# A change to a kernel

A Trainium2 kernel in Tile. Each change is traced through the code before it is run; then its result is given, and at the end why.

## The inputs

From the reference program:

~~~python
D_MODEL = 2048
BATCH = 1
SEQ = 512
DEPTH = 1
BLK = 128
WINDOW = 128
HA = 16
KV_A = 2
G_A = HA // KV_A
DH_A = 64
HB = 8
DH_B = 64
N_BUCKETS = 32
MAX_DISTANCE = 128
H_BIAS = HA + HB
MEM_LEN = 256
HC = 4
DH_C = 128
D_FF = ((8 * D_MODEL // 3 + 255) // 256) * 256
QA_W = HA * DH_A
KVA_W = KV_A * DH_A
QB_W = HB * 2 * DH_B
VB_W = HB * 2 * DH_B
SPLITS = [QA_W, KVA_W, KVA_W, QB_W, QB_W, VB_W, D_MODEL, D_MODEL]
IN_WIDTH = sum(SPLITS)
SPLIT_IDX = [int(v) for v in np.cumsum(SPLITS)[:-1]]
LN_EPS = 1e-5
kernel_name = "hybrid_swa_sink_diffattn_deepnorm_layer"
_first_inputs = setup_inputs
~~~

The reference program's inputs, by name, type and shape:

~~~text
x: float32 [1, 512, 2048]
mem: float32 [1, 256, 2048]
rel_bias_table: float32 [32, 24]
w_in: float32 [1, 2048, 8448]
sinks: float32 [1, 16]
lambda_q1: float32 [1, 64]
lambda_k1: float32 [1, 64]
lambda_q2: float32 [1, 64]
lambda_k2: float32 [1, 64]
subln_w: float32 [1, 128]
w_branch_a: float32 [1, 1024, 2048]
w_branch_b: float32 [1, 1024, 2048]
w_o: float32 [1, 2048, 2048]
ln1_g: float32 [1, 2048]
ln1_b: float32 [1, 2048]
w_cq: float32 [1, 2048, 512]
w_mem_kv: float32 [1, 2048, 1024]
w_co: float32 [1, 512, 2048]
ln2_g: float32 [1, 2048]
ln2_b: float32 [1, 2048]
w_gate_up: float32 [1, 2048, 11264]
w_down: float32 [1, 5632, 2048]
ln3_g: float32 [1, 2048]
ln3_b: float32 [1, 2048]
~~~

## The kernel

This version passes the check below. Parts that the changes do not touch are left out, as marked.

~~~python
import math
from contextlib import ExitStack
import numpy as np
import concourse.bass as bass
import concourse.tile as tile
from concourse import mybir
from concourse.masks import make_identity
from concourse._compat import with_exitstack
F32 = mybir.dt.float32
F32R = mybir.dt.float32r
AF = mybir.ActivationFunctionType
ALU = mybir.AluOpType
AX = mybir.AxisListType
P = 128
S = 512
D = 2048
NT = S // P
KD = D // P
HA, HB, HC = 16, 8, 4
FF = 5632
MEM = 256
NB = 32
EPS = 1e-5
NEG = -1e30
ALPHA = 2.0 ** 0.25
LAM_INIT = 0.8 - 0.6 * math.exp(-0.0)
U = 640
G2 = 256
HALF = (slice(0, 64), slice(64, 128))
FF_BLOCKS = (5, 5, 1)
NF = FF // 512
HK = KD // 2
HT = S // 2
C_KV = 1024
C_QB, C_KB, C_VB, C_GA, C_GB = 1280, 2304, 3328, 4352, 6400
W_IN_BLOCKS = (
# ... lines 37 to 43 left out
QUARTERS = {"11": (0, 0), "12": (0, FF), "22": (D // 2, FF), "21": (D // 2, 0)}
W_GU_BLOCKS = [
# ... lines 46 to 48 left out
def _down_blocks():
    out, k = [], 0
    for n in FF_BLOCKS:
        out += [(k * 512, n * 512, c * 512, 512) for c in range(4)]
        k += n
    return out
W_DOWN_BLOCKS = _down_blocks()
# ... lines 56 to 67 left out
        row = np.where(ok, bucket, NB)
        out[row, i, np.arange(U)] = 1.0
    return out
class Sides:
    def __init__(self):
        self.waiting, self.active, self.most = [], [], 2
    def add(self, gen):
        self.waiting.append(gen)
    def _refill(self):
        while self.waiting and len(self.active) < self.most:
            self.active.append([self.waiting.pop(0), 0.0, 0.0])
    def _step(self, a):
        try:
            a[1], a[2] = next(a[0]) or 0.0, 0.0
        except StopIteration:
            self.active.remove(a)
    def tick(self, us):
        self._refill()
        for a in self.active:
            a[2] += us
        for a in self.active:
            if a[2] >= a[1]:
                self._step(a)
                return True
        return False
    def drain(self):
        while self.waiting or self.active:
            if not self.tick(0.25):
                for a in self.active:
                    a[2] += 0.25
@with_exitstack
def layer_kernel(ctx, tc, x, xT, memT, table, onehot, w_in, sinks, lams, subw, w_a, w_b, w_o,
                 lns, lnT, w_cq, w_kv, w_co, w_gu, w_down, out):
    nc = tc.nc
    cp = ctx.enter_context(tc.tile_pool(name="const", bufs=1))
    sm = ctx.enter_context(tc.tile_pool(name="small", bufs=4))
    wst = ctx.enter_context(tc.tile_pool(name="wst", bufs=3))
    phase, side = (ctx.enter_context(ExitStack()) for _ in range(2))
    def open_pool(name, bufs, on, **kw):
        return on.enter_context(tc.tile_pool(name=name, bufs=bufs, reuse_waits="tile", **kw))
    quad = open_pool("quad", 8, phase)
    act = open_pool("act", 51, side)
    dr = ctx.enter_context(tc.tile_pool(name="dr", bufs=1, space=bass.MemoryType.DRAM))
    psp = ctx.enter_context(tc.tile_pool(name="psp", bufs=8, space=bass.MemoryType.PSUM))
    uid = [0]
    def nm(s):
        uid[0] += 1
        return f"{s}_{uid[0]}"
    def at(dt=F32, s="t", pool=None):
        pool = pool or act
        return pool.tile([P, 512], dt, tag=pool.name, name=nm(s))
    def bank(s="ps"):
        return psp.tile([P, 512], F32, tag="ps", name=nm(s))
    def small(n, s="s"):
        return sm.tile([P, n], F32, tag=f"{s}{n}", name=nm(s))
    def f32(ap):
        return ap.bitcast(F32)
    def split(h, l, src, scale=None):
        if scale is None:
            nc.scalar.copy(h, src)
            nc.vector.tensor_sub(l, src, f32(h))
        else:
            nc.scalar.mul(h, src, scale)
            nc.vector.scalar_tensor_tensor(l, src, scale, f32(h), ALU.mult, ALU.subtract)
    def dma(o, i):
        nc.sync.dma_start(o, i)
    def dma_aside(o, i):
        nc.gpsimd.dma_start(o, i)
    def bcast(dst, row):
        dma_aside(dst, row.partition_broadcast(P))
    sides = Sides()
    class Weight:
        def __init__(self, ap, blocks):
            self.ap, self.at, n = ap, {}, 0
            for key, k, g in blocks:
                self.at[key] = (n, k, g)
                n += k * g
        def chunks(self, key):
            off, k, g = self.at[key]
            kt, kc = k // P, 1024 // g
            v = self.ap[off : off + k * g].rearrange("(p k g) -> p k g", p=P, k=kt)
            return [(v[:, k0 : k0 + kc, :], kc, g) for k0 in range(0, kt, kc)]
    class Feed:
        def __init__(self, order):
            self.chunks = [c for w, key in order for c in w.chunks(key)]
            self.keys = [(w, key) for w, key in order for _ in w.chunks(key)]
            self.raw, self.parts = [], []
            self.used = 0
            self.into = {}
            self.limit = next(i for i, (w, _) in enumerate(self.keys) if w is W_dn)
        def load_to(self, n):
            n = min(n, self.limit)
            for src, kc, g in self.chunks[len(self.raw) : n]:
                t = wst.tile([P, 1024], F32, tag="raw", name=nm("raw"))
                v = t.rearrange("p (k g) -> p k g", k=kc)
                step = kc if self.raw else 1
                for k in range(0, kc, step):
                    dma(v[:, k : k + step, :], src[:, k : k + step, :])
                self.raw.append(t)
        def split_to(self, n):
            n = min(n, len(self.chunks), self.limit)
            self.load_to(n)
            while len(self.parts) < n:
                i = len(self.parts)
                _, kc, g = self.chunks[i]
                hl = self.into.get(i) or [
                    wst.tile([P, 1024], F32R, tag=s, name=nm(s)) for s in ("wh", "wl")
# ... lines 175 to 179 left out
                self.parts.append([t.rearrange("p (k g) -> p k g", k=kc) for t in hl])
        def next(self, w, key, ahead=2):
            i = self.used
            assert self.keys[i] == (w, key), (i, key, self.keys[i][1])
            self.used += 1
            self.split_to(i + 1 if i + 1 in self.into else i + 1 + ahead)
            self.load_to(len(self.parts) + 2)
            (h, l), self.parts[i] = self.parts[i], None
            return [(h[:, j, :], l[:, j, :]) for j in range(self.chunks[i][1])]
        def stream(self, w, key, ahead=2):
            k = 0
            for _ in w.chunks(key):
                for h, l in self.next(w, key, ahead):
                    yield k, h, l
                    k += 1
    def mm3(ps, ah, al, bh, bl, start, stop, **kw):
        us = bh.shape[-1] / 2400
        nc.tensor.matmul(ps, ah, bh, start=start, stop=False, **kw)
        sides.tick(us)
        nc.tensor.matmul(ps, ah, bl, start=False, stop=False, **kw)
        sides.tick(us)
        nc.tensor.matmul(ps, al, bh, start=False, stop=stop, **kw)
        sides.tick(us)
    def gemm_t(w, key, xs, before=None, ahead=2):
        ps = [bank() for _ in range(2)]
        last = len(xs) - 1
        for k, wh, wl in feed.stream(w, key, ahead):
            if before:
                before(k)
            xh, xl = xs[k]
            for i in range(2):
                c = slice(i * P, (i + 1) * P)
                mm3(ps[i], wh[:, c], wl[:, c], xh, xl, k == 0, k == last)
        return ps
    def gemm_n(w, key, xs, done, tail=1):
        ps = [bank() for _ in range(NT)]
        last = len(xs) - 1
        n = len(w.chunks(key))
        k0 = 0
        def part(t, k, wh, wl):
            c = slice(t * P, (t + 1) * P)
            mm3(ps[t], xs[k][0][:, c], xs[k][1][:, c], wh, wl, k == 0, k == last)
        for _ in range(n - tail):
            for wh, wl in feed.next(w, key):
                for t in range(NT):
                    part(t, k0, wh, wl)
                k0 += 1
        rest = [hl for i in range(tail) for hl in feed.next(w, key, 2 - i)]
        for t in range(NT):
            for i, (wh, wl) in enumerate(rest):
                part(t, k0 + i, wh, wl)
            done(t, ps[t])
# ... lines 232 to 237 left out
    W_co = Weight(w_co, [(i, 512, 512) for i in range(4)])
# ... lines 239 to 256 left out
    feed = Feed(order())
    ident = cp.tile([P, P], F32, name="ident")
    make_identity(nc, ident)
    def new_quads(s):
        return [
            (quad.tile([P, 4, S], F32R, tag="quad", name=nm(s + "h")),
             quad.tile([P, 4, S], F32R, tag="quad", name=nm(s + "l")))
            for _ in range(4)
        ]
    def kslices(quads):
        return [(h[:, i, :], l[:, i, :]) for h, l in quads for i in range(4)]
    xs = kslices(new_quads("x"))
    xraw = []
    def x_load(n):
        while len(xraw) < min(n, KD):
            k = len(xraw)
            t = at(s="xraw")
            dma(t, xT[k * P : (k + 1) * P, :])
            xraw.append(t)
    def x_split(k):
        x_load(k + 6)
        if k < KD:
            split(*xs[k], xraw[k])
# ... lines 280 to 285 left out
    tab = cp.tile([NB + 1, HA + HB], F32, name="tab")
    nc.vector.memset(tab[NB : NB + 1, :], NEG)
    dma_aside(tab[:NB, :], table)
    rv_d = dr.tile([HA + HB, U], F32, name="rv_d")
    rep_d = dr.tile([HA + HB, P, U], F32, name="rep_d")
    ohs = []
    for i, u0, un in ((0, 256, 384), (1, 0, 320), (1, 320, 320)):
        ohs.append(at(s="oh"))
        dma_aside(ohs[-1][: NB + 1, :un], onehot[:, i, u0 : u0 + un])
    def make_rows():
        yield 4.0
        for oh, n0, n, u0, un in ((ohs[0], 0, HA, 256, 384), (ohs[1], HA, HB, 0, 320),
                                  (ohs[2], HA, HB, 320, 320)):
            rp = bank("rp")
            nc.tensor.matmul(rp[:n, :un], tab[:, n0 : n0 + n], oh[: NB + 1, :un],
                             start=True, stop=True)
            rv = at(s="rv")
            nc.vector.tensor_copy(rv[:n, :un], rp[:n, :un])
            dma_aside(rv_d[n0 : n0 + n, u0 : u0 + un], rv[:n, :un])
            yield
        for h0, h1, u0 in ((0, 4, 256), (4, 16, 256), (16, 24, 0)):
            dma_aside(rep_d[h0:h1, :, u0:],
                      rv_d[h0:h1, u0:].unsqueeze(1).broadcast_to([h1 - h0, P, U - u0]))
    sides.add(make_rows())
    def toeplitz(dst, head, j0, n):
        base = rep_d[head, 0:1, 0:1]
        src = bass.AP(base.tensor, base.offset + 127 + j0, [[U - 1, P], [1, n]])
        dma_aside(dst, src)
    sink = cp.tile([P, HA], F32, name="sink")
    bcast(sink, sinks)
    lt = cp.tile([P, 256], F32, name="lt")
    bcast(lt, lams)
    sub_w = cp.tile([P, 1], F32, name="sub_w")
    dma_aside(sub_w, subw.rearrange("(p o) -> p o", o=1))
    ln_gb = cp.tile([P, 6, KD], F32, name="ln_gb")
    dma_aside(ln_gb, lnT)
    mhalf = cp.tile([P, 4], F32, name="mhalf")
    nc.vector.memset(mhalf, -0.5)
    ps = gemm_t(W_in, C_KV, xs, before=lambda k: x_split(k + 2))
    kd = [[at(F32R, "kd") for _ in range(2)] for _ in range(2)]
    kh, kl = at(F32R, "kh"), at(F32R, "kl")
    split(kh, kl, ps[0])
    for g in range(2):
        for half in (g, 1 - g):
            for i, part in enumerate((kh, kl)):
                dma_aside(kd[g][i][HALF[half], :], part[HALF[g], :])
# ... lines 332 to 334 left out
    def make_va():
        vp = bank("vp")
        for t in range(NT):
            nc.tensor.transpose(vp[:, t * P : (t + 1) * P], vat[:, t * P : (t + 1) * P], ident)
            yield
        v4 = vp.rearrange("p (k g d) -> p k g d", k=NT, g=2)
        for g in range(2):
            src = v4[:, :, g, :].unsqueeze(2).broadcast_to([P, NT, 2, 64])
            split(*(t.rearrange("p (k r d) -> p k r d", k=NT, r=2) for t in vd[g]), src)
    sides.add(make_va())
    def rsqrt(dst, src, scale):
        n = dst.shape[-1]
        t = small(4, "rs")
        nc.vector.tensor_scalar(t[:, :n], src, scale, EPS, ALU.mult, ALU.add)
        nc.gpsimd.tensor_tensor(dst, t[:, :n], mhalf[:, :n], ALU.pow)
    def stacked(ps):
        h, l = at(F32R, "qh"), at(F32R, "ql")
        split(h, l, ps, 0.125)
        q = [at(F32R, "q2") for _ in range(2)]
        for s in range(2):
            dma_aside(q[s][HALF[s], :], h[HALF[s], :])
            dma_aside(q[s][HALF[1 - s], :], l[HALF[s], :])
        return q
    def scores2(ps, q, k, kl):
        nc.tensor.matmul(ps, q, k, start=True, stop=False)
        yield
        nc.tensor.matmul(ps, q, kl, start=False, stop=True)
        yield
    def cols(i, n=1):
        return slice(i * P, (i + n) * P)
    oa = [None] * 8
# ... lines 366 to 426 left out
        o_ps = [bank("o"), bank("o")]
        o4 = [o.rearrange("p (s n q) -> p s n q", s=2, n=2) for o in o_ps]
        for i, kb, src, dst, first, last in (
            (0, 0, slice(0, 2), slice(0, 2), True, False),
            (0, 1, 0, 1, False, True),
            (1, 1, 1, 0, True, False),
            (1, 2, slice(0, 2), slice(0, 2), False, False),
            (1, 3, 0, 1, False, True),
# ... lines 435 to 447 left out
    negsink = cp.tile([P, HA], F32, name="negsink")
# ... lines 449 to 451 left out
    lsum = cp.tile([P, 4], F32, name="lsum")
# ... lines 453 to 457 left out
    neglam = cp.tile([P, 1], F32, name="neglam")
    nc.vector.tensor_sub(neglam, lsum[:, 3:4], lsum[:, 2:3])
    nc.vector.tensor_scalar_add(neglam, neglam, -LAM_INIT)
    for gi in range(4):
        ps = gemm_t(W_in, G2 * gi, xs)
        for i in range(2):
            sides.add(attn_a(2 * gi + i, stacked(ps[i])))
    def load_vb(half):
        vb = [at(s="vb") for _ in range(NT)]
        gemm_n(W_in, C_VB + 512 * half, xs, lambda t, ps: nc.scalar.copy(vb[t], ps))
        return vb
    obT = [None] * HB
    def attn_b(h, q, kh, kl, vb):
        bias = at(s="biasb")
        toeplitz(bias, HA + h, 0, 512)
        yield 18.0
        o_ps = None
# ... lines 475 to 532 left out
    for hp in range(4):
        if hp % 2 == 0:
            vb = load_vb(hp // 2)
        for h in (2 * hp, 2 * hp + 1):
# ... lines 537 to 545 left out
            sides.add(attn_b(h, q, kh, kl2, vb))
    def gated(c0, w, srcs, first):
        hl = None
        for i in range(8):
# ... lines 550 to 576 left out
    class Norm:
        def __init__(self, i, z):
            self.i, self.z = i, z
            self.st = [cp.tile([P, 4, 6], F32, tag=f"st{t}", name=nm("st")) for t in range(NT)]
            self.rows, self.mv, self.scaled = {}, [None] * NT, set()
        def row(self, which, c, t=None):
            if (which, c) not in self.rows:
                t = at(s="lnrow") if t is None else t
                i = 2 * self.i + which
                bcast(t, lns[i : i + 1, c * 512 : (c + 1) * 512])
                self.rows[which, c] = t
            return self.rows[which, c]
        def stats(self, t, c):
            nc.vector.bn_stats(self.st[t][:, c, :], self.z[t][c])
        def moments(self, t):
            mv = small(4, f"mv{t}")
            nc.vector.bn_aggr(mv[:, 0:2], self.st[t].rearrange("p c s -> p (c s)"))
            neg = small(1, f"neg{t}")
            nc.vector.tensor_scalar_mul(neg, mv[:, 0:1], -1.0)
            rsqrt(mv[:, 2:3], mv[:, 1:2], 1.0)
            nc.gpsimd.tensor_mul(mv[:, 3:4], neg, mv[:, 2:3])
            self.mv[t] = mv
        def scale(self, t, c, into=None):
            if (t, c) in self.scaled:
                return
            self.scaled.add((t, c))
            old, mv = self.z[t][c], self.mv[t]
            z = self.z[t][c] = old if into is None else into
            nc.scalar.activation(z, old, AF.Identity, bias=mv[:, 3:4], scale=mv[:, 2:3])
            nc.vector.tensor_mul(z, z, self.row(0, c))
        def transposed(self, parts):
            b = ln_gb[:, 2 * self.i + 1, :]
            for k in range(KD):
                if k % 4 == 0:
                    for t in range(NT):
                        self.scale(t, k // 4)
                tp = bank("hT")
                for t in range(NT):
                    nc.tensor.transpose(tp[:, cols(t)], self.z[t][k // 4][:, cols(k % 4)], ident)
                    yield
                h, l = parts[k]
                nc.scalar.activation(h, tp, AF.Identity, bias=b[:, k : k + 1])
                nc.vector.scalar_tensor_tensor(l, tp, b[:, k : k + 1], f32(h), ALU.add,
                                               ALU.subtract)
        def add_bias(self):
            for c in range(4):
                for t in range(NT):
                    z = self.z[t][c]
                    nc.vector.tensor_add(z, z, self.row(1, c))
    side.close()
    act = open_pool("act1", 35, phase)
    rows_pool = open_pool("rows", 4, side, side="right")
    zp = open_pool("zp", 16, side, side="right")
    z = [[None] * 4 for _ in range(NT)]
    ln1 = Norm(0, z)
    for c in range(4):
        for t in range(NT):
            z[t][c] = at(s="z", pool=zp)
            dma_aside(z[t][c], x[cols(t), c * 512 : (c + 1) * 512])
        ln1.row(0, c)
        def done(t, ps, c=c):
            nc.vector.scalar_tensor_tensor(z[t][c], z[t][c], ALPHA, ps, ALU.mult, ALU.add)
            ln1.stats(t, c)
            if c == 3:
                ln1.moments(t)
        gemm_n(W_o, c, mix, done)
    ms = []
    for k in range(0, KD, 2):
        raw, mh, ml = at(s="mraw"), at(F32R, "mh"), at(F32R, "ml")
        dma_aside(raw.rearrange("p (k m) -> p k m", k=2),
                  memT[k * P : (k + 2) * P, :].rearrange("(k p) m -> p k m", p=P))
        split(mh, ml, raw)
        ms += [(mh[:, i * MEM : (i + 1) * MEM], ml[:, i * MEM : (i + 1) * MEM]) for i in range(2)]
    h1s = kslices(new_quads("h1"))
    sides.add(ln1.transposed(h1s))
    def mem_gemm(i):
        ps = [bank("kv") for _ in range(2)]
        for k, wh, wl in feed.stream(W_kv, i):
            for t in range(2):
                mm3(ps[t], ms[k][0][:, cols(t)], ms[k][1][:, cols(t)], wh, wl, k == 0,
                    k == KD - 1)
        return ps
    km = []
    for ps in mem_gemm(0):
        km.append(at(s="km"))
# ... lines 662 to 664 left out
    def make_kc():
        yield 1.5
        for i in range(2):
            tp = bank("kT")
            for j in range(2):
                for t in range(2):
                    nc.tensor.transpose(tp[:, cols(2 * j + t)], km[t][:, cols(2 * i + j)], ident)
                    yield
            split(*kc[i], tp)
    sides.add(make_kc())
    pcT = [None] * HC
    def attn_c(h, qt):
# ... lines 677 to 679 left out
        for t2 in range(2):
# ... lines 681 to 700 left out
        for t2 in range(2):
# ... lines 702 to 707 left out
            for kb in range(2):
                split(*(part[:, cols(2 * t2, 2)] for part in pTs[kb]), tp[:, cols(2 * kb, 2)])
        pcT[h] = pTs
    for qi in range(2):
        ps = gemm_t(W_cq, qi, h1s)
        for j in range(2):
            qt = at(F32R, "qh"), at(F32R, "ql")
            split(*qt, ps[j], 128.0 ** -0.5)
            sides.add(attn_c(2 * qi + j, qt))
    vc = []
    for ps in mem_gemm(1):
        vc.append((at(F32R, "vch"), at(F32R, "vcl")))
        split(*vc[-1], ps)
    sides.drain()
    oc = []
    for h in range(HC):
        o_ps = bank("oc")
        for kb in range(2):
            mm3(o_ps, *(part[:, cols(h)] for part in vc[kb]), *pcT[h][kb], kb == 0, kb == 1)
        oc.append((at(F32R, "och"), at(F32R, "ocl")))
        split(*oc[h], o_ps)
    ln1.add_bias()
    ln2 = Norm(1, z)
    for c in range(4):
        ln2.row(0, c, at(s="lnrow", pool=rows_pool))
        def done(t, ps, c=c):
            nc.vector.scalar_tensor_tensor(z[t][c], z[t][c], ALPHA, ps, ALU.mult, ALU.add)
            ln2.stats(t, c)
            if c == 3:
                ln2.moments(t)
        gemm_n(W_co, c, oc, done, tail=2)
    phase.close()
    rp = open_pool("rp", 13, phase)
    def rt(s):
        return rp.tile([P, 1024], F32, tag="rp", name=nm(s))
    def z_tiles():
        both = [[rt("z") for _ in range(2)] for _ in range(NT)]
        return [[both[t][c % 2][:, (c // 2) * 512 : (c // 2) * 512 + 512] for c in range(4)]
                for t in range(NT)]
    zs = z_tiles()
    for c in (0, 2, 1, 3):
        for t in range(NT):
            ln2.scale(t, c, zs[t][c])
    z = zs
    side.close()
    sp = open_pool("sp", 14, phase)
    gp = open_pool("gp", 6, side, side="right")
    def st(s, dt=F32R):
        return sp.tile([P, 2048], dt, tag="sp", name=nm(s))
    OPS = ("a11", "s1", "s2n", "s4", "s3", "a12", "a22")
    s_hl = {op: [st(op).rearrange("p (k q) -> p k q", k=HK) for _ in range(2)] for op in OPS}
    def token_operands(j):
        b = ln_gb[:, 2 * ln2.i + 1, :]
        halves = []
        for half in range(2):
            raw = rt("sraw")
            r4 = raw.rearrange("p (h k q) -> p h k q", h=2, k=2)
            for i in range(2):
                k = 2 * j + i + half * HK
                tp = bank("hT")
                for t in range(NT):
                    nc.tensor.transpose(tp[:, cols(t)], z[t][k // 4][:, cols(k % 4)], ident)
                nc.scalar.activation(r4[:, :, i, :], tp.rearrange("p (h q) -> p h q", h=2),
                                     AF.Identity, bias=b[:, k : k + 1])
            halves.append([raw[:, :512], raw[:, 512:]])
        (a11, a21), (a12, a22) = halves
        x, y = rt("ssum"), rt("ssum")
        s1, s2n, s4, s3 = x[:, :512], x[:, 512:], y[:, :512], y[:, 512:]
        made = {"a11": a11, "s1": s1, "s2n": s2n, "s4": s4, "s3": s3, "a12": a12, "a22": a22}
        for op in OPS:
            if op == "s1":
                nc.vector.tensor_sub(s1, a22, a21)
            elif op == "s2n":
                nc.vector.scalar_tensor_tensor(s2n, a11, -1.0, s1, ALU.mult, ALU.subtract)
            elif op == "s4":
                nc.vector.scalar_tensor_tensor(s4, s2n, -1.0, a12, ALU.mult, ALU.subtract)
            elif op == "s3":
                nc.vector.tensor_sub(s3, a11, a21)
            v = made[op].rearrange("p (k q) -> p k q", k=2)
            split(*(x[:, 2 * j : 2 * j + 2, :] for x in s_hl[op]), v)
    class Quarters:
        ORDER = ("11", "t1", "t2", "22", "t3", "21", "t4")
        NEED = {"11": 0, "12": 1, "22": 2, "21": 5}
        def __init__(self):
            self.loads = [(28 * g + 4 * n + c, g, q, c) for g in range(NF)
                          for q, n in self.NEED.items() for c in range(4)]
            self.raw, self.parts, self.made, self.loaded = {}, [], 0, 0
        def load_to(self, n):
            while self.loaded < len(self.loads) and self.loads[self.loaded][0] < n:
                _, g, q, c = self.loads[self.loaded]
                i = 16 * g + 4 * list(QUARTERS).index(q) + c
                self.raw[g, q, c] = t = rt("r" + q)
                dma(t, w_gu[i * P * 1024 : (i + 1) * P * 1024].rearrange("(p f) -> p f", p=P))
                self.loaded += 1
        def make_to(self, n):
            while self.made < min(n, 28 * NF):
                g, i = divmod(self.made, 28)
                op, c = self.ORDER[i // 4], i % 4
                self.load_to(self.made + 1)
                r = {q: self.raw.get((g, q, c)) for q in QUARTERS}
                if op == "t1":
                    src = wst.tile([P, 1024], F32, tag="raw", name=nm("t1"))
                    nc.vector.tensor_add(src, r["11"], r["12"])
                elif op == "t2":
                    src = r["11"]
                    nc.vector.tensor_add(r["12"], r["12"], r["22"])
                    nc.vector.tensor_add(src, src, r["12"])
                elif op == "t4":
                    src = r["21"]
                    nc.vector.tensor_add(src, src, r["11"])
                else:
                    src = r["12" if op == "t3" else op]
                hl = [wst.tile([P, 1024], F32R, tag=s, name=nm(s)) for s in ("wh", "wl")]
                split(*hl, src)
                self.parts.append(hl)
                self.made += 1
        def next(self, n):
            self.make_to(n + 3)
            self.load_to(n + 10)
            p, self.parts[n] = self.parts[n], None
            return p
    quarters = Quarters()
    quarters.load_to(1)
    for j in range(4):
        token_operands(j)
        if j == 1:
            quarters.load_to(4)
    z_d = [[dr.tile([P, 512], F32, name=nm("z_d")) for _ in range(4)] for _ in range(NT)]
    for c in (0, 2, 1, 3):
        for t in range(NT):
            dma_aside(z_d[t][c], z[t][c])
    acts_d = [dr.tile([NT, P, 512], F32, name=nm("acts_d")) for _ in range(NF)]
    def seven(g):
        x, y, w = ([bank(s) for _ in range(2)] for s in "xyw")
        def product(i, acc, first, last):
            sh, sl = s_hl[OPS[i]]
            for c in range(4):
                h, l = quarters.next(28 * g + 4 * i + c)
                for j in range(2):
                    k = 2 * c + j
                    for t in range(2):
                        mm3(acc[t], sh[:, k, cols(t)], sl[:, k, cols(t)],
                            h[:, j * 512 : j * 512 + 512], l[:, j * 512 : j * 512 + 512],
                            first and k == 0, last and k == HK - 1, skip_group_check=True)
        def each(f):
            out = [at(s="g", pool=gp) for _ in range(2)]
            for t in range(2):
                f(t, out[t])
            return out
        product(0, x, True, False)
        p1 = each(lambda t, o: nc.scalar.copy(o, x[t]))
        product(1, w, True, False)
        w1 = each(lambda t, o: nc.vector.tensor_add(o, w[t], p1[t]))
        product(2, y, True, False)
        u2 = each(lambda t, o: nc.vector.tensor_add(o, y[t], p1[t]))
        if g == NF - 1:
            for j in range(FF_BLOCKS[0]):
                sides.add(hidden(j))
        product(3, w, False, True)
        for t in range(2):
            nc.vector.scalar_tensor_tensor(u2[t], w[t], -1.0, u2[t], ALU.mult, ALU.subtract)
        product(4, y, False, False)
        for t in range(2):
            nc.vector.scalar_tensor_tensor(w1[t], y[t], -1.0, w1[t], ALU.mult, ALU.subtract)
        product(5, x, False, True)
        for t in range(2):
            nc.scalar.activation(x[t], x[t], AF.Silu)
            nc.vector.tensor_mul(u2[t], u2[t], x[t])
            dma_aside(acts_d[g][t], u2[t])
        product(6, y, False, True)
        for t in range(2):
            nc.vector.tensor_add(p1[t], y[t], p1[t])
            nc.scalar.activation(p1[t], p1[t], AF.Silu)
            nc.vector.tensor_mul(w1[t], w1[t], p1[t])
            dma_aside(acts_d[g][2 + t], w1[t])
    hid = [[None] * 4 for _ in range(NF)]
    def hidden(g):
        raw = [rt("araw") for _ in range(2)]
        for i in range(2):
            dma(raw[i].rearrange("p (t f) -> p t f", t=2),
                acts_d[g][2 * i : 2 * i + 2].rearrange("t p f -> p t f"))
        h, l = (st(s) for s in ("ah", "al"))
        yield 6.0
        for i in range(4):
            tp = bank("aT")
            for t in range(NT):
                nc.tensor.transpose(tp[:, cols(t)],
                                    raw[t // 2][:, (t % 2) * 512 + i * P :][:, :P], ident)
                yield
            hid[g][i] = [x[:, i * 512 : i * 512 + 512] for x in (h, l)]
            split(*hid[g][i], tp)
    class Hidden:
        def __init__(self, g0, n, on=None):
            self.g0, self.n, self.on = g0, 4 * n, on
        def __len__(self):
            return self.n
        def __getitem__(self, k):
            if self.on:
                self.on(k)
            while hid[self.g0 + k // 4][k % 4] is None:
                sides.tick(0.25)
            return hid[self.g0 + k // 4][k % 4]
    with tc.manual_schedule(engines={mybir.EngineType.PE}):
        for g in range(NF):
            if g == NF - 1:
                feed.limit = len(feed.chunks)
            seven(g)
    side.close()
    rows_pool = open_pool("rows2", 4, side, side="right")
    z = z_tiles()
    for c in range(4):
        for t in range(NT):
            dma_aside(z[t][c], z_d[t][c])
    ln2.rows, ln2.z = {}, z
    for c in range(4):
        ln2.row(1, c, at(s="lnrow", pool=rows_pool))
    ln3 = Norm(2, z)
    block, blocks = 0, []
    for bi, n in enumerate(FF_BLOCKS):
        blocks.append((block * 512, block, n))
        block += n
    for bi, (rows, g0, n) in enumerate(blocks[:-1]):
        if bi == 0:
            for g in (n, n + 1):
                sides.add(hidden(g))
        for c in range(4):
            asked = set()
            def on(k, c=c, bi=bi, n=n, asked=asked):
                if bi == 0 and c == 3 and k % 4 == 0 and 4 <= k <= 4 * (n - 2):
                    if k not in asked:
                        asked.add(k)
                        sides.add(hidden(n + 1 + k // 4))
                if bi == 1 and c == 1 and k == 0 and k not in asked:
                    asked.add(k)
                    sides.add(hidden(NF - 1))
            def done(t, ps, c=c, first=bi == 0):
                if first:
                    nc.vector.tensor_add(z[t][c], z[t][c], ln2.row(1, c))
                    nc.vector.scalar_tensor_tensor(z[t][c], z[t][c], ALPHA, ps, ALU.mult,
                                                   ALU.add)
                else:
                    nc.vector.tensor_add(z[t][c], z[t][c], ps)
            gemm_n(W_dn, (rows, c * 512), Hidden(g0, n, on), done)
    sides.drain()
    blocks = [(blocks[-1][0], Hidden(*blocks[-1][1:]))]
    rows, acts = blocks[0]
    row_tiles = [rt("lnrow") for _ in range(4)]
    for i in range(8):
        if feed.used + i >= len(feed.parts):
            wd_ = st("wd")
            feed.into[feed.used + i] = (wd_[:, :1024], wd_[:, 1024:])
        ln3.row(i % 2, i // 2, row_tiles[i // 2][:, (i % 2) * 512 : (i % 2) * 512 + 512])
    wd = {}
    def finish(t, c):
        ln3.scale(t, c)
        eng = nc.gpsimd if t < NT - 1 or c % 2 == 0 else nc.vector
        eng.tensor_add(z[t][c], z[t][c], ln3.row(1, c))
        dma(out[cols(t), c * 512 : (c + 1) * 512], z[t][c])
    for t in range(NT):
        for c in range(4):
            if t == 0:
                wd[c] = [hl for _ in range(2) for hl in feed.next(W_dn, (rows, c * 512))]
            ps = bank()
            for k, (wh, wl) in enumerate(wd[c]):
                mm3(ps, acts[k][0][:, cols(t)], acts[k][1][:, cols(t)], wh, wl, k == 0, k == 3)
            if t:
                finish(t - 1, c)
# ... lines 975 to 979 left out
def _blocks(w, blocks):
    parts = []
    for r, k, c, g in blocks:
        b = w[r : r + k, c : c + g].reshape(k // P, P, g).transpose(1, 0, 2)
        parts.append(b.reshape(-1))
    return np.ascontiguousarray(np.concatenate(parts))
def kernel(**inputs):
# ... lines 987 to 1019 left out
    for name, v in given.items():
        v = np.ascontiguousarray(v)
        arrays[f"in_{name}"] = v
        args.append(nc.dram_tensor(f"in_{name}", v.shape, mybir.dt.from_np(v.dtype),
                                   kind="ExternalInput").ap())
    out = nc.dram_tensor("out", (S, D), F32, kind="ExternalOutput").ap()
# ... lines 1026 to 1030 left out
~~~

## The check

Each version is built for the chip and then run in the instruction-level simulator with its race detector on. The run must end, and the outputs must be finite and agree with the reference within bounds. A version can fail by a data race, a semaphore race, a deadlock, NaN or inf, wrong values, a read of memory that it has not written, or a refusal by the build. The simulator fills memory that was never written with NaN and refuses most reads of bytes that still belong to an earlier tile. Tile gives a tile its slot at its first write; tiles of one tag take their slots in the order in which the code first writes them, while other ready work may be reordered; a deadlock over slots is found when the kernel is built.

## Change 1, to the kernel above

~~~diff
--- before.py
+++ after.py
@@ -304,8 +304,8 @@
             dma_aside(rv_d[n0 : n0 + n, u0 : u0 + un], rv[:n, :un])
             yield
         for h0, h1, u0 in ((0, 4, 256), (4, 16, 256), (16, 24, 0)):
-            dma_aside(rep_d[h0:h1, :, u0:],
-                      rv_d[h0:h1, u0:].unsqueeze(1).broadcast_to([h1 - h0, P, U - u0]))
+            dma(rep_d[h0:h1, :, u0:],
+                rv_d[h0:h1, u0:].unsqueeze(1).broadcast_to([h1 - h0, P, U - u0]))
     sides.add(make_rows())
     def toeplitz(dst, head, j0, n):
         base = rep_d[head, 0:1, 0:1]
@@ -624,14 +624,15 @@
                     z = self.z[t][c]
                     nc.vector.tensor_add(z, z, self.row(1, c))
     side.close()
-    act = open_pool("act1", 35, phase)
-    rows_pool = open_pool("rows", 4, side, side="right")
+    act = open_pool("act1", 39, phase)
     zp = open_pool("zp", 16, side, side="right")
     z = [[None] * 4 for _ in range(NT)]
+    for t in (2, 3, 0, 1):
+        for c in range(4):
+            z[t][c] = at(s="z", pool=zp)
     ln1 = Norm(0, z)
     for c in range(4):
         for t in range(NT):
-            z[t][c] = at(s="z", pool=zp)
             dma_aside(z[t][c], x[cols(t), c * 512 : (c + 1) * 512])
         ln1.row(0, c)
         def done(t, ps, c=c):
@@ -727,98 +728,68 @@
         oc.append((at(F32R, "och"), at(F32R, "ocl")))
         split(*oc[h], o_ps)
     ln1.add_bias()
-    ln2 = Norm(1, z)
-    for c in range(4):
-        ln2.row(0, c, at(s="lnrow", pool=rows_pool))
-        def done(t, ps, c=c):
-            nc.vector.scalar_tensor_tensor(z[t][c], z[t][c], ALPHA, ps, ALU.mult, ALU.add)
-            ln2.stats(t, c)
-            if c == 3:
-                ln2.moments(t)
-        gemm_n(W_co, c, oc, done, tail=2)
     phase.close()
-    rp = open_pool("rp", 13, phase)
+    rp = open_pool("rp", 11, phase)
+    gp = open_pool("gp", 6, phase)
+    sps = [open_pool("sp", 11, phase)]
     def rt(s):
         return rp.tile([P, 1024], F32, tag="rp", name=nm(s))
+    def st(s, dt=F32R):
+        sp = sps[st.n % 14 // 11]
+        st.n += 1
+        return sp.tile([P, 2048], dt, tag=sp.name, name=nm(s))
+    st.n = 0
     def z_tiles():
         both = [[rt("z") for _ in range(2)] for _ in range(NT)]
         return [[both[t][c % 2][:, (c // 2) * 512 : (c // 2) * 512 + 512] for c in range(4)]
                 for t in range(NT)]
-    zs = z_tiles()
-    for c in (0, 2, 1, 3):
-        for t in range(NT):
-            ln2.scale(t, c, zs[t][c])
-    z = zs
-    side.close()
-    sp = open_pool("sp", 14, phase)
-    gp = open_pool("gp", 6, side, side="right")
-    def st(s, dt=F32R):
-        return sp.tile([P, 2048], dt, tag="sp", name=nm(s))
-    OPS = ("a11", "s1", "s2n", "s4", "s3", "a12", "a22")
-    s_hl = {op: [st(op).rearrange("p (k q) -> p k q", k=HK) for _ in range(2)] for op in OPS}
-    def token_operands(j):
-        b = ln_gb[:, 2 * ln2.i + 1, :]
-        halves = []
-        for half in range(2):
-            raw = rt("sraw")
-            r4 = raw.rearrange("p (h k q) -> p h k q", h=2, k=2)
-            for i in range(2):
-                k = 2 * j + i + half * HK
-                tp = bank("hT")
-                for t in range(NT):
-                    nc.tensor.transpose(tp[:, cols(t)], z[t][k // 4][:, cols(k % 4)], ident)
-                nc.scalar.activation(r4[:, :, i, :], tp.rearrange("p (h q) -> p h q", h=2),
-                                     AF.Identity, bias=b[:, k : k + 1])
-            halves.append([raw[:, :512], raw[:, 512:]])
-        (a11, a21), (a12, a22) = halves
-        x, y = rt("ssum"), rt("ssum")
-        s1, s2n, s4, s3 = x[:, :512], x[:, 512:], y[:, :512], y[:, 512:]
-        made = {"a11": a11, "s1": s1, "s2n": s2n, "s4": s4, "s3": s3, "a12": a12, "a22": a22}
-        for op in OPS:
-            if op == "s1":
-                nc.vector.tensor_sub(s1, a22, a21)
-            elif op == "s2n":
-                nc.vector.scalar_tensor_tensor(s2n, a11, -1.0, s1, ALU.mult, ALU.subtract)
-            elif op == "s4":
-                nc.vector.scalar_tensor_tensor(s4, s2n, -1.0, a12, ALU.mult, ALU.subtract)
-            elif op == "s3":
-                nc.vector.tensor_sub(s3, a11, a21)
-            v = made[op].rearrange("p (k q) -> p k q", k=2)
-            split(*(x[:, 2 * j : 2 * j + 2, :] for x in s_hl[op]), v)
     class Quarters:
         ORDER = ("11", "t1", "t2", "22", "t3", "21", "t4")
+        FIRST = ("11", "21", "t1", "t2", "22", "t3", "t4")
         NEED = {"11": 0, "12": 1, "22": 2, "21": 5}
         def __init__(self):
-            self.loads = [(28 * g + 4 * n + c, g, q, c) for g in range(NF)
-                          for q, n in self.NEED.items() for c in range(4)]
+            self.loads = [(28 * g + 4 * (n if g or q == "21" else 0) + c, g, q, c)
+                          for g in range(NF) for q, n in self.NEED.items() for c in range(4)]
             self.raw, self.parts, self.made, self.loaded = {}, [], 0, 0
+        def src(self, g, q, c):
+            i = 16 * g + 4 * list(QUARTERS).index(q) + c
+            return w_gu[i * P * 1024 : (i + 1) * P * 1024].rearrange("(p f) -> p f", p=P)
         def load_to(self, n):
             while self.loaded < len(self.loads) and self.loads[self.loaded][0] < n:
                 _, g, q, c = self.loads[self.loaded]
-                i = 16 * g + 4 * list(QUARTERS).index(q) + c
-                self.raw[g, q, c] = t = rt("r" + q)
-                dma(t, w_gu[i * P * 1024 : (i + 1) * P * 1024].rearrange("(p f) -> p f", p=P))
+                if q == "22" and c < 3:
+                    t = wst.tile([P, 1024], F32, tag="raw", name=nm("raw"))
+                else:
+                    t = rt("r" + q)
+                self.raw[g, q, c] = t
+                dma(t, self.src(g, q, c))
+                if g == 0 and q == "12":
+                    self.add(t, "22", c)
                 self.loaded += 1
+        def add(self, t, q, c):
+            nc.gpsimd.dma_start(t, self.src(0, q, c), accum_op=ALU.add)
         def make_to(self, n):
             while self.made < min(n, 28 * NF):
                 g, i = divmod(self.made, 28)
-                op, c = self.ORDER[i // 4], i % 4
+                op, c = (self.ORDER if g else self.FIRST)[i // 4], i % 4
                 self.load_to(self.made + 1)
                 r = {q: self.raw.get((g, q, c)) for q in QUARTERS}
-                if op == "t1":
-                    src = wst.tile([P, 1024], F32, tag="raw", name=nm("t1"))
-                    nc.vector.tensor_add(src, r["11"], r["12"])
+                src = r[{"t1": "11", "t2": "11", "t3": "12", "t4": "21"}.get(op, op)]
+                if op == "21" and g == 0:
+                    src = wst.tile([P, 1024], F32, tag="raw", name=nm("raw"))
+                    dma(src, self.src(g, op, c))
+                elif op == "t1" and g:
+                    nc.vector.tensor_add(src, src, r["12"])
                 elif op == "t2":
-                    src = r["11"]
-                    nc.vector.tensor_add(r["12"], r["12"], r["22"])
-                    nc.vector.tensor_add(src, src, r["12"])
+                    if g:
+                        nc.vector.tensor_add(r["12"], r["12"], r["22"])
+                    nc.vector.tensor_add(src, src, r["22"])
                 elif op == "t4":
-                    src = r["21"]
                     nc.vector.tensor_add(src, src, r["11"])
-                else:
-                    src = r["12" if op == "t3" else op]
                 hl = [wst.tile([P, 1024], F32R, tag=s, name=nm(s)) for s in ("wh", "wl")]
                 split(*hl, src)
+                if g == 0 and op == "11":
+                    self.add(src, "12", c)
                 self.parts.append(hl)
                 self.made += 1
         def next(self, n):
@@ -827,59 +798,177 @@
             p, self.parts[n] = self.parts[n], None
             return p
     quarters = Quarters()
-    quarters.load_to(1)
-    for j in range(4):
-        token_operands(j)
-        if j == 1:
-            quarters.load_to(4)
+    quarters.load_to(4)
+    ops = {s: st(s) for s in ("a11h", "a11l", "s3l", "s1l", "s1h", "s2nl", "s4l", "a12h", "a12l",
+                              "s3h", "a22l")}
+    def part(s, c):
+        return ops[s][:, c * 512 : c * 512 + 512]
+    def op_split(op, c, raw=None):
+        h, l = part(op + "h", c), part(op + "l", c)
+        split(h, l, f32(l if raw is None else raw))
+    def op_sum(dst, a, b, c, neg=False):
+        o, a, b = (f32(part(s, c)) for s in (dst, a, b))
+        if neg:
+            nc.vector.scalar_tensor_tensor(o, a, -1.0, b, ALU.mult, ALU.subtract)
+        else:
+            nc.vector.tensor_sub(o, a, b)
+    ln2 = Norm(1, z)
+    g_col, b_col = (ln_gb[:, 2 + i, :] for i in range(2))
     z_d = [[dr.tile([P, 512], F32, name=nm("z_d")) for _ in range(4)] for _ in range(NT)]
-    for c in (0, 2, 1, 3):
-        for t in range(NT):
-            dma_aside(z_d[t][c], z[t][c])
+    def normed(t, c, aside=False):
+        mv, r = ln2.mv[t], z[t][c]
+        if aside:
+            nc.scalar.activation(r, r, AF.Identity, bias=mv[:, 3:4], scale=mv[:, 2:3])
+        else:
+            nc.vector.tensor_scalar(r, r, mv[:, 2:3], mv[:, 3:4], ALU.mult, ALU.add)
+        dma_aside(z_d[t][c], r)
+    def transposed(half, k0, dst, c):
+        tp = bank("hT")
+        for i in range(2):
+            for t in range(2):
+                k = k0 + i
+                nc.tensor.transpose(tp[:, cols(2 * i + t)],
+                                    z[2 * half + t][k // 4][:, cols(k % 4)], ident)
+        o = f32(part(dst, c))
+        for i in range(2):
+            q, k = slice(i * 256, i * 256 + 256), k0 + i
+            nc.scalar.activation(o[:, q], tp[:, q], AF.Identity, bias=b_col[:, k : k + 1],
+                                 scale=g_col[:, k : k + 1])
+    def first_half(c):
+        if c < 4:
+            transposed(0, 2 * c, "s3l", c)
+            op_split("a11", c, part("s3l", c))
+        else:
+            transposed(0, 2 * c, "s4l", c - 4)
+            op_split("a12", c - 4, part("s4l", c - 4))
+    def second_half(c):
+        transposed(1, HK + 2 * c, "a22l", c)
+        transposed(1, 2 * c, "s3h", c)
+        op_sum("s1l", "a22l", "s3h", c)
+        op_sum("s2nl", "s3l", "s1l", c, True)
+        op_split("s1", c)
+    after = [[] for _ in range(28)]
+    for c in range(4):
+        after[4 + c] = [lambda c=c: second_half(c)]
+        after[8 + c] = [lambda c=c: (op_sum("s4l", "s2nl", "s4l", c, True), op_split("s2n", c))]
+        after[12 + c] = [lambda c=c: op_split("s4", c)]
+        after[16 + c] = [lambda c=c: (op_sum("s3l", "s3l", "s3h", c), op_split("s3", c))]
+        after[20 + c] = [lambda c=c: op_split("a22", c)]
+    after[0] = [lambda: first_half(2), lambda: first_half(3),
+                lambda: (normed(0, 2), normed(1, 2))]
+    after[1] = [lambda: first_half(4), lambda: first_half(5),
+                lambda: (normed(0, 3), normed(1, 3))]
+    after[2] = [lambda: first_half(6), lambda: first_half(7),
+                lambda: (normed(2, 2), normed(3, 2))]
+    after[3] = [lambda: (normed(2, 0), normed(3, 0)), lambda: (normed(2, 1), normed(3, 1))]
+    after[5].insert(0, lambda: (normed(2, 3), normed(3, 3)))
+    PE_order = tc.manual_schedule(engines={mybir.EngineType.PE})
+    in_order = tc.manual_schedule(engines={mybir.EngineType.DVE, mybir.EngineType.Activation})
+    for c in range(4):
+        if c == 3:
+            PE_order.__enter__()
+            in_order.__enter__()
+        def done(t, ps, c=c):
+            if c == 3 and t == 1:
+                normed(0, 0, True)
+                normed(0, 1, True)
+            if c == 3 and t == 2:
+                first_half(0)
+            nc.vector.scalar_tensor_tensor(z[t][c], z[t][c], ALPHA, ps, ALU.mult, ALU.add)
+            ln2.stats(t, c)
+            if c == 3:
+                ln2.moments(t)
+            if c == 3 and t == 0:
+                quarters.make_to(1)
+            if c == 3 and t == 1:
+                normed(1, 0)
+                normed(1, 1)
+            if c == 3 and t == 2:
+                first_half(1)
+        gemm_n(W_co, c, oc, done, tail=2)
     acts_d = [dr.tile([NT, P, 512], F32, name=nm("acts_d")) for _ in range(NF)]
+    OPS = {"11": "a11", "t1": "s1", "t2": "s2n", "22": "s4", "t3": "s3", "21": "a12", "t4": "a22"}
     def seven(g):
-        x, y, w = ([bank(s) for _ in range(2)] for s in "xyw")
-        def product(i, acc, first, last):
-            sh, sl = s_hl[OPS[i]]
+        acc = {}
+        made = {}
+        def product(n, op, s, first, last):
+            if s not in acc:
+                acc[s] = [bank(s) for _ in range(2)]
+            sh, sl = (ops[OPS[op] + i].rearrange("p (k q) -> p k q", k=HK) for i in "hl")
             for c in range(4):
-                h, l = quarters.next(28 * g + 4 * i + c)
+                h, l = quarters.next(28 * g + 4 * n + c)
                 for j in range(2):
                     k = 2 * c + j
                     for t in range(2):
-                        mm3(acc[t], sh[:, k, cols(t)], sl[:, k, cols(t)],
+                        mm3(acc[s][t], sh[:, k, cols(t)], sl[:, k, cols(t)],
                             h[:, j * 512 : j * 512 + 512], l[:, j * 512 : j * 512 + 512],
                             first and k == 0, last and k == HK - 1, skip_group_check=True)
+                if g == 0:
+                    for f in after[4 * n + c]:
+                        f()
+                    if (n, c) == (1, 3):
+                        side.close()
+                        sps.append(open_pool("sp2", 3, side, side="right"))
+                        for s_ in ("s2nh", "s4h", "a22h"):
+                            ops[s_] = st(s_)
         def each(f):
             out = [at(s="g", pool=gp) for _ in range(2)]
             for t in range(2):
                 f(t, out[t])
             return out
-        product(0, x, True, False)
-        p1 = each(lambda t, o: nc.scalar.copy(o, x[t]))
-        product(1, w, True, False)
-        w1 = each(lambda t, o: nc.vector.tensor_add(o, w[t], p1[t]))
-        product(2, y, True, False)
-        u2 = each(lambda t, o: nc.vector.tensor_add(o, y[t], p1[t]))
-        if g == NF - 1:
-            for j in range(FF_BLOCKS[0]):
-                sides.add(hidden(j))
-        product(3, w, False, True)
-        for t in range(2):
-            nc.vector.scalar_tensor_tensor(u2[t], w[t], -1.0, u2[t], ALU.mult, ALU.subtract)
-        product(4, y, False, False)
-        for t in range(2):
-            nc.vector.scalar_tensor_tensor(w1[t], y[t], -1.0, w1[t], ALU.mult, ALU.subtract)
-        product(5, x, False, True)
-        for t in range(2):
-            nc.scalar.activation(x[t], x[t], AF.Silu)
-            nc.vector.tensor_mul(u2[t], u2[t], x[t])
+        def do(n, op):
+            if op == "11":
+                product(n, op, "x", True, False)
+                x = acc["x"]
+                made["p1"] = each(lambda t, o: nc.scalar.copy(o, x[t]))
+            elif op == "t1":
+                product(n, op, "w", True, False)
+                w, p1 = acc["w"], made["p1"]
+                made["w1"] = each(lambda t, o: nc.vector.tensor_add(o, w[t], p1[t]))
+            elif op == "t2":
+                product(n, op, "y", True, False)
+                y, p1 = acc["y"], made["p1"]
+                made["u2"] = each(lambda t, o: nc.vector.tensor_add(o, y[t], p1[t]))
+            elif op == "22":
+                product(n, op, "w", False, True)
+                w, u2 = acc["w"], made["u2"]
+                for t in range(2):
+                    nc.vector.scalar_tensor_tensor(u2[t], w[t], -1.0, u2[t], ALU.mult,
+                                                   ALU.subtract)
+                    if "act" in made:
+                        up(t)
+            elif op == "t3":
+                product(n, op, "y", False, False)
+                y, w1 = acc["y"], made["w1"]
+                for t in range(2):
+                    nc.vector.scalar_tensor_tensor(w1[t], y[t], -1.0, w1[t], ALU.mult,
+                                                   ALU.subtract)
+            elif op == "21":
+                product(n, op, "x", False, True)
+                made["act"] = acc["x"]
+                for t in range(2):
+                    nc.scalar.activation(acc["x"][t], acc["x"][t], AF.Silu)
+                    if "u2" in made:
+                        up(t)
+            else:
+                product(n, op, "y", False, True)
+                y, p1, w1 = acc["y"], made["p1"], made["w1"]
+                for t in range(2):
+                    nc.vector.tensor_add(p1[t], y[t], p1[t])
+                    nc.scalar.activation(p1[t], p1[t], AF.Silu)
+                    nc.vector.tensor_mul(w1[t], w1[t], p1[t])
+                    dma_aside(acts_d[g][2 + t], w1[t])
+        def up(t):
+            u2 = made["u2"]
+            nc.vector.tensor_mul(u2[t], u2[t], made["act"][t])
             dma_aside(acts_d[g][t], u2[t])
-        product(6, y, False, True)
-        for t in range(2):
-            nc.vector.tensor_add(p1[t], y[t], p1[t])
-            nc.scalar.activation(p1[t], p1[t], AF.Silu)
-            nc.vector.tensor_mul(w1[t], w1[t], p1[t])
-            dma_aside(acts_d[g][2 + t], w1[t])
+        for n, op in enumerate(quarters.ORDER if g else quarters.FIRST):
+            do(n, op)
+            if g == 0 and n == 2:
+                in_order.__exit__(None, None, None)
+            if g == NF - 1 and n == 2:
+                for j in range(FF_BLOCKS[0]):
+                    sides.add(hidden(j))
     hid = [[None] * 4 for _ in range(NF)]
     def hidden(g):
         raw = [rt("araw") for _ in range(2)]
@@ -907,20 +996,16 @@
             while hid[self.g0 + k // 4][k % 4] is None:
                 sides.tick(0.25)
             return hid[self.g0 + k // 4][k % 4]
-    with tc.manual_schedule(engines={mybir.EngineType.PE}):
-        for g in range(NF):
-            if g == NF - 1:
-                feed.limit = len(feed.chunks)
-            seven(g)
-    side.close()
-    rows_pool = open_pool("rows2", 4, side, side="right")
+    for g in range(NF):
+        if g == NF - 1:
+            feed.limit = len(feed.chunks)
+        seven(g)
+    PE_order.__exit__(None, None, None)
     z = z_tiles()
     for c in range(4):
         for t in range(NT):
             dma_aside(z[t][c], z_d[t][c])
     ln2.rows, ln2.z = {}, z
-    for c in range(4):
-        ln2.row(1, c, at(s="lnrow", pool=rows_pool))
     ln3 = Norm(2, z)
     block, blocks = 0, []
     for bi, n in enumerate(FF_BLOCKS):
@@ -942,7 +1027,9 @@
                     sides.add(hidden(NF - 1))
             def done(t, ps, c=c, first=bi == 0):
                 if first:
-                    nc.vector.tensor_add(z[t][c], z[t][c], ln2.row(1, c))
+                    for i, f in enumerate((nc.vector.tensor_mul, nc.vector.tensor_add)):
+                        f(z[t][c], z[t][c], ln2.row(i, c, at(s="lnrow", pool=gp)
+                                                    if t == 0 else None))
                     nc.vector.scalar_tensor_tensor(z[t][c], z[t][c], ALPHA, ps, ALU.mult,
                                                    ALU.add)
                 else:
@@ -951,7 +1038,8 @@
     sides.drain()
     blocks = [(blocks[-1][0], Hidden(*blocks[-1][1:]))]
     rows, acts = blocks[0]
-    row_tiles = [rt("lnrow") for _ in range(4)]
+    row_tiles = [t[:, i * 1024 : i * 1024 + 1024] for t in (st("lnrow", F32) for _ in range(2))
+                 for i in range(2)]
     for i in range(8):
         if feed.used + i >= len(feed.parts):
             wd_ = st("wd")
~~~

### Trace

1. Hunks in order.
- `rep_d` broadcast moves from `dma_aside` to `dma`.
- `act1` 35 to 39; `rows` removed; `z` tiles created in order t = 2, 3, 0, 1.
- `phase.close()` moves ahead of the `W_co` gemm; pools `rp` 11, `gp` 6, `sp` 11; `st` chooses by `st.n % 14 // 11`.
- `Quarters`: order `FIRST` for g = 0, accumulating DMAs, `"22"` chunks c < 3 in `wst` tag `raw`, t1 in place, t2 adds `r["22"]`.
- New `ops`, `normed`, `transposed`, `first_half`, `second_half`, `after`; manual schedules open at c == 3.
- `seven` rewritten; `side.close()` and `sp2` at (n, c) = (1, 3).
- `rows2` removed; ln2 rows come from `gp`; `row_tiles` from `st`.

2. `rep_d` on the SP queue: a plain float32 DRAM copy, no cast or accumulate, last dim contiguous. Largest case 12 × 128 = 1536 descriptors, far below 65,535. Writers of `rv_d` and readers of `rep_d` use the same tile names as before.

3. Space per partition after `phase.close()`: `rp` 11 × 4 = 44 KiB, `gp` 6 × 2 = 12, `sp` 11 × 8 = 88, `zp` 16 × 2 = 32, `wst` 3 tags × 3 × 4 = 36; total 212 KiB. After `sp2` replaces `zp`: 204 KiB. The passing code peaks at 13 × 4 + 14 × 8 + 12 + 36 = 212 KiB, so the new peak equals a total that already fits.

4. Is `oc` still alive? `oc` comes from `at(F32R, "och")`, pool `act1`, which is on `phase`. `phase.close()` now precedes `gemm_n(W_co, c, oc, done, tail=2)`, which reads `oc[k]` in all four trips. `rp`, `gp` and `sp` (144 KiB) open over the space of `quad` (64) and `act1` (78), 142 KiB. Pools open with `reuse_waits="tile"`. Whether the builder refuses a read after the close, or makes new tiles wait for those reads, is not printed. If it waits: `a11h`, `a11l`, `s3l` are first written in `first_half(0)` at c = 3, t = 2, before the t = 3 matmuls that still read `oc` on a hand-ordered PE. That write only has to follow the t = 3 matmuls, and the first PE reader of these tiles, product 0, comes later; `first_half(1)` uses a second bank, also free. No cycle forms. The same question arises with `zp`: `second_half(1..3)` and `normed(2, 3)` run before the close at (1, 3), since `after[4..7]` belong to n = 1. So `zp` has no late read. `oc` remains open as a possible refusal.

5. Weight algebra, g ≥ 1. Old t1 = B11 + B12; t2 = B11 + B12 + B22; t3 = B12 + B22; t4 = B21 + t2. New: t1 writes `r["11"]` = B11 + B12; t2 sets `r["12"]` += B22 and `r["11"]` += B22, the same sums. For g = 0: `self.add(src, "12", c)` after the split gives t1; `self.add(t, "22", c)` gives t3 in `r["12"]`; `"21"` is reloaded into `raw`; t4 = `r["21"]` + `r["11"]`. Accumulate issues from GpSimd, which the Trainium skill, DMA: Bandwidth & Descriptors, requires. Both adds name the tile, so they follow its load, and the one on the `"11"` tile follows its split.

6. Operand algebra. `first_half(0..3)` puts raw a11 in `s3l`; `(4..7)` puts raw a12 in `s4l`. `second_half`: s1 = a22 − a21, s2n = −a11 − s1; `after[8+c]`: s4 = −s2n − a12, before `op_split("s2n")` overwrites `s2nl`; `after[16+c]`: s3 = a11 − a21, then `s3h` is overwritten. Readiness under `FIRST`: s1 at n = 2 from `after[4..7]`, s2n at n = 3, s4 at n = 4, s3 at n = 5, a22 at n = 6; each is made one product earlier. `s2nh`, `s4h`, `a22h` exist from (1, 3), before `after[8]`. `normed` covers all 16 (t, c): `first_half(4)` reads `z[0..1][2]`, normed in `after[0]`; `(6)` reads c = 3, normed in `after[1]`; `second_half(0)` needs `z[2..3][2]` and `[0]`, from `after[2]`, `after[3]`; `second_half(2)` needs c = 3, inserted in `after[5]`. Gamma goes in as `scale=g_col`, and again on reload from `z_d` through `ln2.row(0)`. Values agree.

7. PSUM. g = 0 holds x from n = 0 until `up` at n = 4, w from n = 2, y from n = 3: 6 banks, with `hT` banks only up to n = 1. `up` runs once, at `"22"` for g = 0 and at `"21"` otherwise.

8. Tag `raw`, 3 slots, g = 0. `self.loads` in list order has keys: 11: 0..3; 12: 0..3; 22: 0..3; 21: 20..23. `load_to(4)` therefore loads all twelve of 11, 12, 22. `"22"` c = 0, 1, 2 take three `raw` tiles. Their readers: `tensor_add(src, src, r["22"])` at t2 (made 12..14) and their split at made 16..18. The `W_co` feed also asks for `raw` tiles after this point: `gemm_n(W_co, ...)` runs 8 chunks, and before it only a lookahead is loaded (`split_to(i + 3)`, `load_to(len(parts) + 2)`, 4 chunks beyond the last used). The cq/kv feed precedes it, so at most chunks 0..3 of `W_co` are loaded before `load_to(4)`; chunks 4..7 are written to `raw` after the three `"22"` tiles.

9. Following it. Tiles of one tag are first written in code order, so the three `"22"` tiles take all three slots, once the earlier `W_co` chunks are split. `W_co` chunk 4 then needs a slot. A slot frees only after the split at made 16, which follows t2's add on `r["11"]`. That split needs `wh`/`wl` slots, 3 each, first written in code order behind the `W_co` splits of chunks 4..7, which need their raw tiles. A cycle. A second one is independent of the feed: at made 4, `op == "21" and g == 0` allocates `wst.tile(..., tag="raw")`, a fourth live `raw` tile; the three holders are released at made 16..18, whose `wh`/`wl` tiles are first written after made 4's. Does any line release a `"22"` tile sooner? `self.add` reads from DRAM through `self.src`, not from the tile, and the condition `q == "22" and c < 3` has no test on g. Nothing does.

10. Remaining places. `rp` at g = 0: 11 × 4, 12 × 4, 22 × 1 = 9, then 21 × 4 from `next(11)`; the `"11"` tiles live to t4 and the c = 3 `"22"` tile frees at made 19, `"12"` from made 20, while 21 is first read at made 24, so 11 slots suffice. `gp` in the down pass rotates 2 rows per c. `order` and the body of `split_to` are left out; the made 4 cycle rests on printed lines only.

11. Weighing. The `raw` cycle holds on every schedule and is found at build. The late reads of `oc` could be refused earlier, which depends on builder behaviour not printed. The forecast is a deadlock over `raw` slots.

Verdict before the run: it deadlocks (chance of passing: 4 in 100).

### Result

The version deadlocked.

~~~text
DeadlockException: Deadlock detected!
Tile r21_1986_10910 (needed by I-10911, InstDMACopy from kernel.py::133) is waiting for a slot of tag 'rp' of pool 'rp' (bufs=11); all of that tag's slots are held by r11_1821_10078, r11_1822_10080, r11_1823_10082, r11_1824_10084, r12_1825_10086, r12_1826_10089, r12_1827_10092, r12_1828_10095, r21_1976_10860, r21_1983_10889, r22_1832_10104.
Tile raw_1870_10149 (needed by I-10150, InstDMACopy from kernel.py::133) is waiting for a slot of tag 'raw' of pool 'wst' (bufs=3); all of that tag's slots are held by raw_1829_10098, raw_1830_10100, raw_1831_10102.
If the tiles on a line above must be live at the same time, raise bufs= for their tag or give some of them another tag.
  line 1114, in kernel: with tile.TileContext(nc) as tc:
~~~

## Trying a fix

Step 9 found this: `raw_1829`, `raw_1830` and `raw_1831` are the first group's three `"22"` tiles, and `raw_1870` is the waiting `W_co` load. `r21_1986` only waits behind them. The first group must leave `raw` slots for the `W_co` stream and its reloads.

~~~diff
--- before.py
+++ after.py
@@ -758,5 +758,5 @@
             while self.loaded < len(self.loads) and self.loads[self.loaded][0] < n:
                 _, g, q, c = self.loads[self.loaded]
-                if q == "22" and c < 3:
+                if q == "22" and (c < 3 if g else c == 3):
                     t = wst.tile([P, 1024], F32, tag="raw", name=nm("raw"))
                 else:
~~~

For g = 0 the `rp` pool now takes 4 + 4 + 3 = 11 tiles, and `raw` keeps one, leaving two slots to rotate for `W_co` and the four `"21"` reloads. The `r21` loads wait for the splits at made 16 to 18 and made 20, before their first use at made 24. Later groups are unchanged. Remaining risks are late reads of `oc`, the accumulating DMAs, and `araw` slots in the last group, which look just sufficient. Chance of passing: 77 in 100.

The patched version was refused by the build.

~~~text
DOES NOT COMPILE: [INTERNAL_ERROR] [NCC_INLA001] Unhandled exception with message: === BIR verification failed ===
Reason: Instruction output is consumed by FP32r matmult I-10803 but is not rounded to FP32r
Instruction: I-10674
Opcode: TensorTensor
Instruction Source: (TensorTensor: I-10674)Source Kernel "kernel:"File "kernel.py",line 814
Output index: 0
Argument AP:
Access Pattern: [[2048,128],[1,512]]
Offset: 0
Memory Location: {s1l_1836_10109}@SB<0,128224>(128x8192)#Internal DebugInfo: <s1l_1836_10109||[128, 2048]>
[cut]
~~~

### A second try, on top of the first

The first fault is gone: the deadlock no longer shows, and a refusal it hid appears, cut after its debug lines. `I-10674` writes plain float32 to `s1l`, which FP32r matmult `I-10803` consumes. That is `op_sum("s1l", ...)`; `op_split` later overwrites the same bytes with rounded values, so the verifier likely counts every writer of the tile. `s2nl`, `s3l`, `s3h`, `s4l` and `a22l` hold unrounded values too. A repair must keep these in float32 tiles without more space. `gp` has free slots then, and a11, a12, s1 and s2n can be rebuilt as h + l. a22 and s3 are split at once, so ten tiles are needed before `zp` closes, with `s2nl` eleventh. `s4l` moves to `sp2`, so the hidden tiles' order over both pools must follow.

~~~diff
--- before.py
+++ after.py
@@ -736,5 +736,5 @@
         return rp.tile([P, 1024], F32, tag="rp", name=nm(s))
     def st(s, dt=F32R):
-        sp = sps[st.n % 14 // 11]
+        sp = sps[int(st.n > 10 if st.n < 14 else 4 <= st.n % 14 < 7)]
         st.n += 1
         return sp.tile([P, 2048], dt, tag=sp.name, name=nm(s))
@@ -800,17 +800,17 @@
     quarters = Quarters()
     quarters.load_to(4)
-    ops = {s: st(s) for s in ("a11h", "a11l", "s3l", "s1l", "s1h", "s2nl", "s4l", "a12h", "a12l",
+    ops = {s: st(s) for s in ("a11h", "a11l", "s3l", "s1l", "s1h", "s2nl", "a22h", "a12h", "a12l",
                               "s3h", "a22l")}
     def part(s, c):
         return ops[s][:, c * 512 : c * 512 + 512]
-    def op_split(op, c, raw=None):
-        h, l = part(op + "h", c), part(op + "l", c)
-        split(h, l, f32(l if raw is None else raw))
-    def op_sum(dst, a, b, c, neg=False):
-        o, a, b = (f32(part(s, c)) for s in (dst, a, b))
-        if neg:
-            nc.vector.scalar_tensor_tensor(o, a, -1.0, b, ALU.mult, ALU.subtract)
-        else:
-            nc.vector.tensor_sub(o, a, b)
+    def op_split(op, c, raw):
+        split(part(op + "h", c), part(op + "l", c), raw)
+    def neg_sum(dst, a, b, c):
+        o = at(s="sum", pool=gp)
+        ah, al, bh, bl = (f32(part(s + i, c)) for s in (a, b) for i in "hl")
+        nc.vector.tensor_add(o, ah, bh)
+        nc.vector.tensor_add(o, o, al)
+        nc.vector.scalar_tensor_tensor(o, o, -1.0, bl, ALU.mult, ALU.subtract)
+        op_split(dst, c, o)
     ln2 = Norm(1, z)
     g_col, b_col = (ln_gb[:, 2 + i, :] for i in range(2))
@@ -823,5 +823,5 @@
             nc.vector.tensor_scalar(r, r, mv[:, 2:3], mv[:, 3:4], ALU.mult, ALU.add)
         dma_aside(z_d[t][c], r)
-    def transposed(half, k0, dst, c):
+    def transposed(half, k0):
         tp = bank("hT")
         for i in range(2):
@@ -830,29 +830,26 @@
                 nc.tensor.transpose(tp[:, cols(2 * i + t)],
                                     z[2 * half + t][k // 4][:, cols(k % 4)], ident)
-        o = f32(part(dst, c))
+        o = at(s="tr", pool=gp)
         for i in range(2):
             q, k = slice(i * 256, i * 256 + 256), k0 + i
             nc.scalar.activation(o[:, q], tp[:, q], AF.Identity, bias=b_col[:, k : k + 1],
                                  scale=g_col[:, k : k + 1])
+        return o
     def first_half(c):
-        if c < 4:
-            transposed(0, 2 * c, "s3l", c)
-            op_split("a11", c, part("s3l", c))
-        else:
-            transposed(0, 2 * c, "s4l", c - 4)
-            op_split("a12", c - 4, part("s4l", c - 4))
+        op_split("a11" if c < 4 else "a12", c % 4, transposed(0, 2 * c))
     def second_half(c):
-        transposed(1, HK + 2 * c, "a22l", c)
-        transposed(1, 2 * c, "s3h", c)
-        op_sum("s1l", "a22l", "s3h", c)
-        op_sum("s2nl", "s3l", "s1l", c, True)
-        op_split("s1", c)
+        a22 = transposed(1, HK + 2 * c)
+        a21 = transposed(1, 2 * c)
+        op_split("a22", c, a22)
+        nc.vector.tensor_sub(a22, a22, a21)
+        op_split("s1", c, a22)
+        nc.vector.tensor_sub(a21, f32(part("a11h", c)), a21)
+        nc.vector.tensor_add(a21, a21, f32(part("a11l", c)))
+        op_split("s3", c, a21)
     after = [[] for _ in range(28)]
     for c in range(4):
         after[4 + c] = [lambda c=c: second_half(c)]
-        after[8 + c] = [lambda c=c: (op_sum("s4l", "s2nl", "s4l", c, True), op_split("s2n", c))]
-        after[12 + c] = [lambda c=c: op_split("s4", c)]
-        after[16 + c] = [lambda c=c: (op_sum("s3l", "s3l", "s3h", c), op_split("s3", c))]
-        after[20 + c] = [lambda c=c: op_split("a22", c)]
+        after[8 + c] = [lambda c=c: neg_sum("s2n", "a11", "s1", c)]
+        after[12 + c] = [lambda c=c: neg_sum("s4", "s2n", "a12", c)]
     after[0] = [lambda: first_half(2), lambda: first_half(3),
                 lambda: (normed(0, 2), normed(1, 2))]
@@ -910,5 +907,5 @@
                         side.close()
                         sps.append(open_pool("sp2", 3, side, side="right"))
-                        for s_ in ("s2nh", "s4h", "a22h"):
+                        for s_ in ("s2nh", "s4h", "s4l"):
                             ops[s_] = st(s_)
         def each(f):
~~~

Every operand tile is now written only by `split`, through its F32R output, which removes the named kind of write everywhere. Pools keep their sizes. In `gp`, two `p1` tiles plus temporaries stay within six, and at `after[12 + c]` `p1`, `w1` and one sum make five. In the last group hidden tiles meet freed slots in both pools before the tensor engine blocks, by a tick count. The order over the pools and any further hidden fault are the risks. Chance of passing: 72 in 100.

The patched version passed the check.

The run confirms that both the slot deadlock and the FP32r refusal are gone; the patched version was not run on a chip. It cures both, the second by keeping unrounded values out of operand tiles. It gives up the raw sums in operand tiles: `s2n` and `s4` are now built from rounded pairs, and `s3` from the pair of a11 and a raw a21, with more vector instructions. A later `"22"` key in `self.loads` might be another place for the first cure. No run tested the new order over `sps` alone.

## Why change 1 failed

By the check's rule, tiles of one tag are first written in code order, so a tile held across a stretch of code must leave slots for every later tile of that tag whose use leads to its release. Loading `"22"` by `rt` at its `NEED` key kept it out of `raw` before. The second rule is the build's: a `TensorTensor` output that feeds an FP32r matmul must be rounded to FP32r. In the code, `op_split("s1", c)` rewrites the named bytes of `s1l` through an F32R output before the matmul that reads them, so the refusal does not show that unrounded values would have reached the matmul. That the verifier counts every writer of the tile is inferred from the message. The old `token_operands` kept raw sums in `rt` tiles.

On a chip. The build stops while the instructions are being ordered, so no program exists and nothing reaches a chip.

The trace in hindsight. Steps 8 and 9 decided it. Step 8's "at most chunks 0..3" rested on the left-out `order` and `split_to`. Step 9's cycle at made 4 is sound but not separately reported; the first patch ended it as well, by leaving two `raw` slots. Step 10 holds, though it does not say that the third `"21"` load waits until made 19, a delay that closes no cycle alone. Step 4's doubt is settled for the check: the patched version keeps the late `oc` reads and passed with the race detector on. Step 6 followed the values and found them in agreement, but did not ask whether each writer of an operand tile rounds to FP32r. The slot deadlock hid that refusal until the second run.

To carry over. When a prefetch key moves earlier or a prefetched tile moves into a shared tag, list every tile of that tag written between the load and its last reader, and check that whenever the count would pass `bufs`, the release that the next tile waits for does not itself depend on that tile's first write or on a later one of the tag. When the operand tile of an FP32r matmul doubles as scratch, check the output type of every write to it as well as the last.
